# A change to a kernel

A Trainium2 kernel in raw Bass. Each change is traced through the code before it is run; then its result is given, and at the end why.

## The inputs

From the reference program:

~~~python
D_MODEL = 1024
BATCH = 1
SEQ = 256
DEPTH = 1
EPS = 1e-6
ROPE_THETA = 500000.0
ROPE_FRACTION = 4
ROT_HEAD_DIM = 64
ROPE_DIM = ROT_HEAD_DIM // ROPE_FRACTION
Q_BLOCK = 128
MAX_POS_OFFSET = 2048
DA_HEADS = 4
DA_QK_DIM = 64
DA_V_DIM = 2 * DA_QK_DIM
DA_WIDTH = DA_HEADS * DA_V_DIM
DS_HEADS = 8
DS_KV_HEADS = 2
DS_HEAD_DIM = 64
DS_WIDTH = DS_HEADS * DS_HEAD_DIM
IDX_HEADS = 8
IDX_DIM = 64
TOPK_MAX = 256
MEM_TOKENS = 256
MEM_HEADS = 4
MEM_HEAD_DIM = 128
MEM_WIDTH = MEM_HEADS * MEM_HEAD_DIM
PEER_HEADS = 8
PEER_N_KEYS = 128
PEER_N_EXPERTS = PEER_N_KEYS * PEER_N_KEYS
PEER_QUERY_DIM = 128
PEER_HALF = PEER_QUERY_DIM // 2
PEER_TOPK = 16
PEER_CHUNK = 128
DA_Q_COLS = DA_HEADS * 2 * DA_QK_DIM
DA_K_COLS = DA_HEADS * 2 * DA_QK_DIM
DA_V_COLS = DA_WIDTH
DS_Q_COLS = DS_WIDTH
DS_K_COLS = DS_KV_HEADS * DS_HEAD_DIM
DS_V_COLS = DS_KV_HEADS * DS_HEAD_DIM
IX_Q_COLS = IDX_HEADS * IDX_DIM
IX_K_COLS = IDX_DIM
IX_W_COLS = IDX_HEADS
GATE_COLS = 2 * D_MODEL
def setup_inputs(seed=0):
    out = dict(first_inputs(seed))
    for name, value in second_inputs(seed + 1).items():
        if name != "x":
            out[name + "_2"] = value
    return out
def setup_inputs(seed=0):
    import zlib
    import numpy as np
    out = dict(_drawn_inputs(seed))
    spreads = {}
    factors = {'da_subln_g': 3.205,
     'gate_bias': 5.436,
     'norm_mem_g': 8.0,
     'mem_kv_norm_g': 6.952,
     'norm_ffn_g': 2.803,
     'ffn_conv_b_2': 8.0,
     'ple_gate_norm_2': 5.828,
     'rw_a0_2': 4.268,
     'rw_k_k_2': 3.586,
     'rw_k_a_2': 2.727,
     'rw_ln_w_2': 3.106,
     'rw_ln_b_2': 8.0,
     'mla_q_norm_2': 8.0,
     'mla_kv_norm_2': 4.988}
    for name, (base, spread) in spreads.items():
        noise = np.random.default_rng([zlib.crc32(name.encode()), seed]).standard_normal(out[name].shape)
        drawn = base * np.exp(spread * noise) if base else spread * noise
        out[name] = __import__('jax').numpy.asarray(drawn.astype(out[name].dtype))
    for name, factor in factors.items():
        out[name] = (out[name] * factor).astype(out[name].dtype)
    return out
~~~

## The kernel

This version passes the check below. Parts that the changes do not touch are left out, as marked.

~~~python
import math
from contextlib import ExitStack, contextmanager
import numpy as np
import concourse.bass as bass
from concourse import mybir
F32 = mybir.dt.float32
I32 = mybir.dt.int32
U32 = mybir.dt.uint32
F32R = mybir.dt.float32r
BF16 = mybir.dt.bfloat16
ALU = mybir.AluOpType
ACT = mybir.ActivationFunctionType
# ... lines 13 to 17 left out
DC = D // P
# ... lines 19 to 23 left out
RING = 4
# ... lines 25 to 186 left out
class Kernel:
    def __init__(self, nc, ctx, dram, out):
# ... lines 189 to 201 left out
        self.bank = [ctx.enter_context(nc.psum_tensor(f"bank{i}", [P, 512], F32)) for i in range(8)]
# ... lines 203 to 212 left out
        self.consts_landed = ctx.enter_context(nc.semaphore("consts_landed"))
# ... lines 214 to 332 left out
    def raw(self, h):
        g, odd = h // 2, h % 2
        if self.of("mla_uq", g):
            whole = self.ring[:, g % RING, :].rearrange("p (b f) -> p b f", f=P)
            return whole[:, :, 64:96] if odd else whole[:, :, 0:64]
        if self.of("mla_uk", g):
            whole = self.ring[:, g % RING, :].rearrange("p (i j f) -> p j i f", i=2, f=P)
            return whole[:, 2 * odd:2 * odd + 2, :, 0:64]
# ... lines 341 to 358 left out
    def stand_in(self, to, count):
        zeros = self.consts[:, CONST_AT["up_strict"], 0:1].broadcast_to([P, T])
        for _ in range(count):
            self.nc.tensor.matmul(to[:, 0:T], self.const("ident"), zeros, start=True, stop=True)
# ... lines 363 to 389 left out
    def segment(self, jobs, gated=None, also=None, bring=None, after=None, whole=None, beside=None,
                gates=None, also_landed=None, turn=0, before=None, bases=None, followed=False, rest=0):
# ... lines 392 to 433 left out
        joins = len(units) if beside is None else next(
            u for u, unit in enumerate(units) if unit.block == GROUP_AT[beside.at] * BLK)
        b0 = units[joins].block // HALF + HALF + beside.late if beside is not None else s1
        stop = s1
        if beside is not None and beside.until is not None:
            stop = GROUP_AT[beside.until] * BLK // HALF - AHEAD - 3
        norms = [(s, start + 1, unit) for s, _, _, start, unit, _ in sources if isinstance(s, Normed)]
        brief = beside is not None and units[0].chunks < DC
        if beside is not None and len(norms) > 1:
# ... lines 443 to 453 left out
        summed = [self.bank[6 if s is also or i and beside is not None else 7][:, 0:T]
# ... lines 455 to 485 left out
        for u, h in parts:
            if u < joins:
                bank = len(room) % (6 if norms or before is not None else 8)
            else:
                bank = sum(joins <= v for v, _ in room) % len(beside.banks)
                bank = beside.banks[bank]
# ... lines 492 to 574 left out
        if whole is not None:
            duties += [(units[0].end + 6 + c, 4, "whole", c) for c in range(norms[0][0].chunks)]
# ... lines 577 to 580 left out
        if beside is not None:
            duties += [(h + 2, 2, "beside dve", h) for h in range(b0, stop)]
            duties += [(h + 3, 2, "beside act", h) for h in range(b0, stop)]
# ... lines 584 to 646 left out
        def share(h):
            if beside is None:
                return 0
            return beside.count * min(h - b0 + 1, stop - b0) // (stop - b0)
# ... lines 651 to 656 left out
        def on_pe(pe):
            seen = 0
            others = beside.pe(pe) if beside is not None else None
# ... lines 660 to 808 left out
            if rest:
# ... lines 810 to 813 left out
                self.stand_in(self.bank[7], rest)
        state = {"kept": False, "inputs": 0, "folds": 0, "act": None, "dve": None}
        def on_act(act, kind, what):
# ... lines 817 to 835 left out
            elif kind == "beside act":
                state["act"] = state["act"] or beside.act(act)
# ... lines 838 to 916 left out
        def on_dve(dve, kind, what):
# ... lines 918 to 941 left out
            elif kind == "beside dve":
                state["dve"] = state["dve"] or beside.dve(dve)
# ... lines 944 to 990 left out
            elif kind == "whole":
# ... lines 992 to 994 left out
                nc.vector.scalar_tensor_tensor(
                    out=whole[:, what, :], in0=norm.source[:, what, :],
# ... lines 997 to 1089 left out
        bank = [b[:, :].rearrange("p (c t) -> p c t", c=2) for b in banks]
# ... lines 1091 to 1313 left out
    def attention_steps(self, tag, groups, work, kept, stat, places, fill=None, lam=None):
# ... lines 1315 to 1334 left out
        def pe_steps(pe):
# ... lines 1336 to 1369 left out
            for i in range(count):
                if i < n:
                    score(i)
                if lam is None and fill is not None and 1 <= i < 5:
                    self.stand_in(self.bank[face_at], 2)
# ... lines 1375 to 1451 left out
    def attention(self, groups, work, kept, fill, before, keys_dealt=()):
# ... lines 1453 to 1470 left out
    def first_mixer(self):
# ... lines 1472 to 1508 left out
        beside = in_turn(together(first, self.choose_steps(qi, ki, tm, sel, idx, stat[:, 200:216], 2)),
# ... lines 1510 to 1512 left out
        beside.at, beside.banks = "gates", (0, 1)
        mix = self.segment([("mix_fm", "fm", h, turned),
# ... lines 1515 to 1518 left out
                           beside=beside, also_landed=(self.consts_landed, 16), before=tables)
        self.run([tables, mix])
        mixed = self.at(8 * T, 8)
        both = work
# ... lines 1523 to 1676 left out
    def peer_scores(self):
# ... lines 1678 to 1684 left out
        self.products([("peer_q", "fm", Normed(x, "norm_ffn_g"), lambda n, c: q[:, n:n + c, :])],
                      bring=(keys, self.dram["sub_keys"]), whole=hn, rest=5)
# ... lines 1687 to 1708 left out
    def expert_scores(self, sc, at):
# ... lines 1710 to 1726 left out
        with nc.Block(no_gpsimd_drain=True) as block:
# ... lines 1728 to 1791 left out
            def _(dve):
# ... lines 1793 to 1798 left out
                whole = -(-made // halves)
                for h in range(made, whole * halves):
                    self.split_low(dve, first + AHEAD + h)
                assert whole <= free_from
# ... lines 1803 to 1806 left out
                for it in range(whole, free_from + 3):
# ... lines 1808 to 1824 left out
    def choose_experts(self, dve, sc, at, chosen):
# ... lines 1826 to 1837 left out
        def best(four, some, of):
# ... lines 1839 to 1844 left out
            for rest in (0, 8):
                part = slice(rest, rest + 8)
# ... lines 1847 to 1857 left out
                for values, scores, _ in four if not rest else []:
# ... lines 1859 to 2153 left out
    def mla(self, segments):
# ... lines 2155 to 2172 left out
        beside = self.key_rope_steps(down[:, 5, :], k, cos, sin, self.at(64 * T, 1)[:, 0, :], 5)
        beside.at, beside.banks, beside.late = "mla_uk", (0, 1, 2, 3), 2
        b = self.segment([("mla_uq", "heads", cq, (Pairs(q, 1), turned)),
                          ("mla_uk", "twos", ckv, Pairs(k, 2)),
                          ("mla_uv", "tm", ckv, lambda h, n, c: v[:, h, n * P:(n + c) * P])],
                         beside=beside, turn=5, before=a, bases=[2 * DC, 2 * DC + 3], rest=4)
        after = b
        flat = self.at(62 * T, 2, 512)
        masks = [self.const("causal_add"), work[:, 6, :]]
        groups = []
        for b in range(TT):
            n = (b + 1) * P
            for half in range(2):
                groups.append(([(q[0:96, h, b * P:n], k[0:96, h, 0:n], n, 96 ** -0.5, masks[b],
                                 [v[:, j, 64 * h:64 * h + 64] for j in range(b + 1)], 5 + half,
                                 64 * (h % 8)) for h in range(8 * half, 8 * half + 8)],
                               out[:, 4 * half:4 * half + 4, b * P:n]))
        dealt = [(self.counter(s), 2) for s in ("turned_act", "turned_dve")]
        beside.dealt = [s for s, _ in dealt]
        self.run([*segments, a, after,
                  self.attention(groups, work, [flat[:, i, :] for i in range(2)], "causal", after, dealt)])
        return out
    def key_rope_steps(self, one, keys, cos, sin, part, bank):
        nc = self.nc
        spun, halfway, roped = (self.counter(s) for s in ("key_spun", "key_swung", "key_roped"))
        count = 6
        def pe_steps(pe):
            for i in range(count):
                if i == 0:
                    nc.tensor.matmul(self.bank[bank][:, 0:T], self.const("rot_2"), one, start=True,
                                     stop=True).then_inc(spun.up(), 1)
                yield
        def dve_steps(dve):
            for i in range(count):
                if i == 0:
                    dve.wait_ge(spun.sem, spun.at(1))
                    nc.vector.tensor_tensor(part, self.bank[bank][:, 0:T], sin, ALU.mult)
                    nc.vector.tensor_tensor(one, one, cos, ALU.mult).then_inc(halfway.up(), 1)
                if i == 1:
                    dve.wait_ge(halfway.sem, halfway.at(1))
                    nc.vector.tensor_tensor(one, one, part, ALU.add).then_inc(roped.up(), 1)
                if i in (3, 5):
                    dve.wait_ge(roped.sem, roped.at(1))
                    nc.vector.tensor_copy(keys[64:96, 4 * i - 8:4 * i - 4, :],
                                          one[64:96, :].unsqueeze(1).broadcast_to([32, 4, T]))\
                        .then_inc(steps.dealt[1].up(), 1)
                yield
        def act_steps(act):
            for i in range(count):
                if i in (2, 4):
                    act.wait_ge(roped.sem, roped.at(1))
                    some = keys[64:96, 4 * i - 8:4 * i - 4, :]
                    nc.scalar.activation(some, one[64:96, :].unsqueeze(1).broadcast_to([32, 4, T]),
                                         ACT.Copy).then_inc(steps.dealt[0].up(), 1)
                yield
        steps = Steps(count, pe_steps, act_steps, dve_steps)
        return steps
    def hybrid(self):
        nc = self.nc
        x, hn = self.x, self.hn
        free = [0]
        def place(chunks, width=T):
            at = free[0]
            free[0] += chunks * width
            assert free[0] <= HYBRID_ROOM - 2 * T
            return self.at(at, chunks, width)
        out, rw = place(8), place(15)
        gate, bonus, rt = place(4), place(4), place(4)
        at, bt, kt, ends = place(4), place(4), place(4), place(16, 4)
        v_tm, folded, centre = place(TT, 512), place(7, L), place(1, P)
        v, work = place(TT, 512), place(16, 3 * P)
        start = free[0]
        mixed, keep, lora = place(15), place(1, 16)[:, 0, :], place(8)
        qk = place(8)
        h = Twice(x, "final_norm_g", "attn_norm_2.0",
                  work.rearrange("p a b -> p (a b)")[:, 0:8 * T].rearrange("p (c t) -> p c t", t=T))
        bent = self.counter("lora_inputs_bent")
        mixing = self.mixing_steps(rw, mixed, keep, bent)
        mixing.at, mixing.until, mixing.banks = "hyb_fm", "lora", (0, 1, 2, 3, 4, 5)
        self.products([("hyb_rw", "fm", h, lambda n, c: rw[:, n:n + c, :]),
                       ("hyb_fm", "fm", h, lambda n, c: qk[:, n:n + c, :]),
                       ("hyb_v", "tm", h, lambda h, n, c: v[:, h, n * P:(n + c) * P]),
                       ("lora", "fm", Held(mixed[:, 12:13, :], bent.sem, bent.at(1)),
# ... lines 2256 to 2262 stand in the diff
        tm = [self.at(8 * T + n * TT * 512, TT, 512) for n in range(3)] + [v_tm]
        inverse, qb, qk_ = place(16, L), place(16, L), place(16, L)
        tnv, ta, gain = place(TT, 512), place(16, L), place(4)
        size = place(1, 16)[:, 0, :]
        slots = [place(16, L) for _ in range(3)]
        slots += [hn[:, n:n + 4, :].rearrange("p c (m i) -> p (c m) i", i=L) for n in (0, 4)]
        self.recurrence(at, bt, kt, rt, tm, inverse, qb, qk_, tnv, ta, slots, folded, bonus, gate, gain,
                        ends, size, v, work, out[:, 0:4, :], out[:, 4:8, :])
        return out
    def mixing_steps(self, rw, mixed, keep, bent):
        nc = self.nc
        ready, faded, done = (self.counter(s) for s in ("output_ready", "tokens_faded", "tokens_mixed"))
        order = [12, 13, 14] + list(range(12))
        count = len(order) + 3
        mu = self.params[:, PARAM_AT["rw_mu_2"]:PARAM_AT["rw_mu_2"] + 15]
        def pe_steps(pe):
            for _ in range(count):
                yield
        def act_steps(act):
            for i in range(count):
                if i == 0:
                    act.wait_ge(ready.sem, ready.at(1))
                if i < len(order):
                    c = order[i]
                    nc.scalar.activation(mixed[:, c, :], rw[:, c, :], ACT.Copy,
                                         scale=keep[:, c:c + 1]).then_inc(faded.up(), 1)
                if i == count - 2:
                    act.wait_ge(done.sem, done.at(3))
                    nc.scalar.activation(mixed[0:64, 12, :], mixed[0:64, 12, :], ACT.Tanh)\
                        .then_inc(bent.up(), 1)
                if i == count - 1:
                    nc.scalar.activation(mixed[:, 13:15, :], mixed[:, 13:15, :], ACT.Sigmoid)\
                        .then_inc(bent.up(), 1)
                yield
        def dve_steps(dve):
            for i in range(count):
                if i == 0:
                    nc.vector.tensor_scalar(keep[:, 0:15], mu, -1.0, 1.0, ALU.mult, ALU.add)\
                        .then_inc(ready.up(), 1)
                if 0 <= i - 1 < len(order):
                    c = order[i - 1]
                    dve.wait_ge(faded.sem, faded.at(i))
                    nc.vector.scalar_tensor_tensor(
                        out=mixed[:, c, 1:T], in0=rw[:, c, 0:T - 1], scalar=mu[:, c:c + 1],
                        in1=mixed[:, c, 1:T], op0=ALU.mult, op1=ALU.add).then_inc(done.up(), 1)
                yield
        return Steps(count, pe_steps, act_steps, dve_steps)
    def branches(self, q, k, work, mixed, lora, bonus, rt, at, bt, kt, ends, v_tm, spare,
                 folded, centre):
        nc = self.nc
        W = 3 * P
        H = 8
        C = math.exp(-0.5)
        r_, k_, v_ = mixed[:, 0:4, :], mixed[:, 4:8, :], mixed[:, 8:12, :]
        sw, a = lora[:, 0:4, :], lora[:, 4:8, :]
        cum, kk, reset, grow = spare[:, 0:4, :], spare[:, 4:8, :], spare[:, 8, :], spare[:, 9:13, :]
        size = spare[:, 13, 0:16]
        by_head, by_token = self.spread_views(rt)
        z_, l_ = (lambda h: work[:, h, :]), (lambda h: work[:, 8 + h, :])
        names = ("dense_scored", "scores_kept", "softplus_parts", "exps_made", "gates_open",
                 "weights_made", "squares_ready", "square_sums_ready", "mean_ready", "root_ready",
                 "values_spread", "sizes_used", "short_sums", "turned", "turned_act", "turned_dve")
        (scored, zs, soft, eased, opened, raised, squared, ready, shrunk, rooted, spread, used, decay,
         turned, kept_act, kept_dve) = (self.counter(s) for s in names)
        decays = self.counter("choice_made")
        with nc.Block(no_gpsimd_drain=True) as block:
            @block.tensor
            def _(pe):
                def score(h):
                    r, c = 64 * (h % 2), h // 2
                    if h >= 4:
                        pe.wait_ge(soft.sem, soft.at(h - 3))
                    bank = self.bank[h % 4]
                    keep, own = self.const("ident"), self.const("strict_add")
                    nc.tensor.matmul(bank[:, 0:P], keep, own, start=True, stop=False)
                    nc.tensor.matmul(bank[:, 0:P], k[r:r + 64, c, 0:P], q[r:r + 64, c, 0:P],
                                     start=False, stop=True)
                    nc.tensor.matmul(bank[:, P:T], k[r:r + 64, c, 0:P], q[r:r + 64, c, P:T],
                                     start=True, stop=True)
                    nc.tensor.matmul(bank[:, T:W], keep, own, start=True, stop=False)
                    nc.tensor.matmul(bank[:, T:W], k[r:r + 64, c, P:T], q[r:r + 64, c, P:T],
# ... lines 2344 to 2349 stand in the diff
                    for c in range(4):
                        ins = nc.tensor.matmul(self.bank[5 + t][:, c * P:(c + 1) * P],
                                               v_[:, c, t * P:(t + 1) * P], centre, start=True,
                                               stop=True)
# ... lines 2354 to 2366 stand in the diff
                    nc.scalar.activation(sw[:, c, :], sw[:, c, :], ACT.Sigmoid,
                                         bias=self.param("rw_w0_2", c)).then_inc(opened.up(), 1)
                for c in range(4):
                    nc.scalar.activation(a[:, c, :], a[:, c, :], ACT.Sigmoid,
                                         bias=self.param("rw_a0_2", c)).then_inc(opened.up(), 1)
                for h in range(H):
                    act.wait_ge(scored.sem, scored.at(h + 1))
                    bank = self.bank[h % 4][:, 0:W]
                    nc.scalar.activation(z_(h), bank, ACT.Copy, scale=64 ** -0.5).then_inc(zs.up(), 1)
                    nc.scalar.activation(l_(h), bank, ACT.Abs, scale=64 ** -0.5).then_inc(soft.up(), 1)
                    if h == 3:
                        act.wait_ge(turned.sem, turned.at(1))
                        nc.scalar.activation(v_tm[:, 0, :], self.bank[5][:, :], ACT.Copy)\
                            .then_inc(kept_act.up(), 1)
                        act.wait_ge(shrunk.sem, shrunk.at(1))
                        self.wide_root(size, by_head).then_inc(rooted.up(), 1)
                        act.wait_ge(decay.sem, decay.at(1))
                        nc.scalar.activation(grow, cum, ACT.Exp, scale=C)
                        nc.scalar.activation(at, at, ACT.Exp, scale=-C).then_inc(decays.up(), 1)
                act.wait_ge(spread.sem, spread.at(1))
                nc.scalar.activation(rt, cum, ACT.Exp, scale=-C).then_inc(decays.up(), 1)
                for h in range(H):
                    act.wait_ge(soft.sem, soft.at(h + 1))
                    nc.scalar.activation(l_(h), l_(h), ACT.Exp, scale=-1.0).then_inc(eased.up(), 1)
                for j in range(2):
                    r, own = slice(64 * j, 64 * j + 64), CONST_AT["up_strict"]
                    nc.scalar.activation(folded[r, 0:6, :], self.consts[r, own:own + 6, r], ACT.Copy)
                    nc.scalar.activation(folded[r, 6, :], self.const("ident")[r, r], ACT.Copy)
            @block.vector
            def _(dve):
                link = self.chain(dve, "dve")
                for c in range(4):
                    nc.vector.tensor_scalar(kk[:, c, :], k_[:, c, :], self.param("rw_k_k_2", c), None,
                                            ALU.mult).then_inc(raised.up(), 1)
                nc.vector.scalar_tensor_tensor(out=centre, in0=self.const("head_ones"),
                                               scalar=-1.0 / 64, in1=self.const("ident"),
                                               op0=ALU.mult, op1=ALU.add)
                dve.wait_ge(raised.sem, raised.at(4))
                nc.vector.tensor_tensor(bt, kk, kk, ALU.mult).then_inc(squared.up(), 1)
                link(nc.vector.memset(reset, 1.0))
                link(nc.vector.memset(reset.rearrange("p (n l) -> p n l", l=L)[:, :, 0:1], 0.0))
                dve.wait_ge(opened.sem, opened.at(4))
                for c in range(4):
                    ins = nc.vector.tensor_tensor_scan(out=cum[:, c, :], data0=reset,
                                                       data1=sw[:, c, :], initial=0.0,
                                                       op0=ALU.mult, op1=ALU.add)
                    ins.then_inc(raised.up(), 1)
                dve.wait_ge(ready.sem, ready.at(1))
                link(nc.vector.tensor_scalar(size, self.bank[7][:, 0:16], 1e-24, None, ALU.max))
                nc.vector.reciprocal(size, size).then_inc(shrunk.up(), 1)
                dve.wait_ge(raised.sem, raised.at(8))
                nc.vector.tensor_tensor(at, cum, sw, ALU.subtract).then_inc(decay.up(), 1)
                dve.wait_ge(turned.sem, turned.at(2))
                nc.vector.tensor_copy(v_tm[:, 1, :], self.bank[6][:, :]).then_inc(kept_dve.up(), 1)
                dve.wait_ge(opened.sem, opened.at(8))
                for c in range(4):
                    link(nc.vector.tensor_scalar(kt[:, c, :], a[:, c, :], -1.0,
                                                 self.param("rw_k_a_2", c), ALU.add, ALU.mult))
                    link(nc.vector.scalar_tensor_tensor(out=k_[:, c, :], in0=kt[:, c, :], scalar=1.0,
                                                        in1=k_[:, c, :], op0=ALU.add, op1=ALU.mult))
                dve.wait_ge(decay.sem, decay.at(1))
                for c in range(4):
                    ins = nc.vector.scalar_tensor_tensor(
                        out=sw[:, c, :], in0=r_[:, c, :], scalar=self.param("rw_r_k_2", c),
                        in1=k_[:, c, :], op0=ALU.mult, op1=ALU.mult)
                ins.then_inc(squared.up(), 1)
                dve.wait_ge(spread.sem, spread.at(1))
                for s, bank in self.banks(5):
                    ins = nc.vector.tensor_tensor(kk[:, s, :], kk[:, s, :], bank, ALU.mult)
                ins.then_inc(used.up(), 1)
                dve.wait_ge(used.sem, used.at(1))
                link(nc.vector.tensor_tensor(bt, kk, a, ALU.mult))
                dve.wait_ge(decays.sem, decays.at(1))
                link(nc.vector.tensor_tensor(bt, bt, grow, ALU.mult))
                link(nc.vector.tensor_tensor(kt, k_, grow, ALU.mult))
                link(nc.vector.scalar_tensor_tensor(
                    out=at.rearrange("p c t -> p (c t)"), in0=kk.rearrange("p c t -> p (c t)"),
                    scalar=-1.0, in1=at.rearrange("p c t -> p (c t)"), op0=ALU.mult, op1=ALU.mult))
                dve.wait_ge(decays.sem, decays.at(2))
                link(nc.vector.tensor_copy(ends[:, :, 0].rearrange("p (c n) -> p c n", c=4),
# ... lines 2447 to 2480 left out
    def recurrence(self, at, bt, kt, rt, tm, W, qb, qk, tnv, ta, slots, folded, bonus, gate, gain,
# ... lines 2482 to 2619 left out
        with nc.Block(no_gpsimd_drain=True) as block:
            @block.tensor
            def _(pe):
# ... lines 2623 to 2643 left out
                    nc.tensor.matmul(bank[r, P:T], vh(1), w[:, T:wide], start=False, stop=True).then_inc(mixes.up(), 1)
                for n, (make, _, _) in enumerate(steps):
                    for b in range(4):
                        if n in pairs and b % 2:
                            continue
                        if b == 2 and 0 <= n - 3 < heads:
                            suffix(n - 3)
                        if b == 2 and 0 <= n - 6 < heads:
                            mix(n - 6)
                        latest = b + (1 if n in pairs else 0)
                        if n:
                            pe.wait_ge(kept.sem, kept.at(4 * (n - 1) + latest + 1))
                        if n - 1 in by_act:
                            pe.wait_ge(seconds.sem, seconds.at(seconds_by(n - 1, latest)))
                        if n == 3 and b == 0:
                            pe.wait_ge(stood.sem, stood.at(4))
                        if n == 8 and b == 0:
                            pe.wait_ge(stood.sem, stood.at(6))
                            bank_free(pe)
                        for ins in make(b) if n in pairs else [make(b)]:
                            ins.then_inc(made.up(), 1)
                    for j, (i, t) in enumerate(turns.get(n, [])):
                        for c in range(4):
                            ins = nc.tensor.transpose(
                                self.bank[4 + j][:, c * P:(c + 1) * P],
                                sources[i][:, c, t * P:(t + 1) * P], self.const("ident"))
                        ins.then_inc(turned.up(), 1)
                    if n == 5:
                        pe.wait_ge(stood.sem, stood.at(6))
                        spread_positions(pe, self.bank[5][:, 0:T])
                def hold(chunks):
                    last = {}
                    for c in range(4):
                        for p in range(2):
                            for n in chunks:
                                t, r = n // 2, rows[n % 2]
                                each = slice(64 * (2 * c + p), 64 * (2 * c + p) + 64)
                                to = quarter(4 + n, 0)[rows[p], c, :]
                                nc.tensor.matmul(to, b_tm[r, t, each], tnv[r, t, each], start=True,
                                                 stop=False)
                                last[n] = nc.tensor.matmul(to, k_tm[r, t, each], v_tm[r, t, each],
                                                           start=False, stop=True)
                    for n in chunks:
                        last[n].then_inc(held.up(), 1)
                def within(t):
                    for h in range(8):
                        each, m = slice(64 * h, 64 * h + 64), 4 * (2 * t + h % 2) + h // 2
                        for r in rows:
                            to = self.bank[t][r, each]
                            nc.tensor.matmul(to, qb[r, m, :], tnv[r, t, each], start=True, stop=False)
                            ins = nc.tensor.matmul(to, qk[r, m, :], v_tm[r, t, each], start=False,
                                                   stop=True)
                    ins.then_inc(inside.up(), 1)
                def move(n):
                    for c in range(4):
                        for r in rows:
                            ins = nc.tensor.matmul(quarter(7, T * (n - 1))[r, c, :], C[r, 4 * n + c, :],
                                                   state[n - 1][r, c, :], start=True, stop=True)
                    ins.then_inc(chained.up(), 1)
                def read(n):
                    for c in range(4):
                        for p in range(2):
                            ins = nc.tensor.matmul(quarter(2 + p, T * (n // 2))[rows[n % 2], c, :],
                                                   rt[rows[p], c, L * n:L * n + L],
                                                   state[n - 1][rows[p], c, :], start=True, stop=True)
                    ins.then_inc(outside.up(), 1)
                pe.wait_ge(kept.sem, kept.at(4 * (done - 1) + 2))
                pe.wait_ge(seconds.sem, seconds.at(seconds_by(by_act[-1], 3)))
                pe.wait_ge(taken.sem, taken.at(heads // 2))
                hold((0, 1))
                within(0)
                pe.wait_ge(kept.sem, kept.at(4 * (done - 1) + 4))
                hold((2,))
                pe.wait_ge(moved.sem, moved.at(1))
                move(1)
                read(1)
                within(1)
                pe.wait_ge(moved.sem, moved.at(2))
                move(2)
                read(2)
# ... lines 2724 to 2729 stand in the diff
                                                  y[:, t, c * P:(c + 1) * P], self.const("ident"))
                    ins.then_inc(turned.up(), 1)
            @block.sync
            def _(sp):
                load(sp)
            @block.scalar
            def _(act):
                for c in range(4):
                    nc.scalar.activation(bonus[:, c, :], bonus[:, c, :], ACT.Identity,
                                         bias=self.param("rw_ln_b_2", c)).then_inc(scaled.up(), 1)
                for h in range(heads):
                    nc.scalar.activation(l_(h), l_(h), ACT.Ln, bias=1.0).then_inc(logged.up(), 1)
                stands = 0
                for n, (_, _, second) in enumerate(steps):
                    for b in range(4) if second is not None else ():
                        act.wait_ge(kept.sem, kept.at(4 * n + b + 1))
                        second(b).then_inc(seconds.up(), 1)
                    for j, (i, t) in enumerate(turns.get(n, [])):
                        stands += 1
                        act.wait_ge(turned.sem, turned.at(stands))
                        nc.scalar.activation(tm[i][:, t, :], self.bank[4 + j][:, :], ACT.Copy)\
                            .then_inc(stood.up(), 1)
                    if 0 <= n - 4 < heads:
                        act.wait_ge(argued.sem, argued.at(n - 4 + 1))
                        nc.scalar.activation(z_(n - 4), z_(n - 4), ACT.Exp).then_inc(expd.up(), 1)
                    if n in (8, 10, 12, 14):
                        c = n // 2 - 4
                        act.wait_ge(mixes.sem, mixes.at(2 * c + 2))
                        nc.scalar.activation(dense[:, c, :], self.bank[4 + c % 2][:, 0:T],
                                             ACT.Copy).then_inc(taken.up(), 1)
                    if n == 4:
                        for c in range(4):
                            nc.scalar.activation(gain[:, c, :], gate[:, c, :], ACT.Copy,
                                                 scale=self.param("rw_ln_w_2", c))\
                                .then_inc(scaled.up(), 1)
                    if n == 12:
                        turn(act)
                        nc.scalar.activation(self.small[:, T:T + 1], self.const("ones")[:, 0:1], ACT.Sqrt)
                for t in range(TT):
                    act.wait_ge(inside.sem, inside.at(t + 1))
                    nc.scalar.activation(y[:, t, :], self.bank[t][:, :], ACT.Copy)\
                        .then_inc(inside_kept.up(), 1)
                for t in range(TT):
                    act.wait_ge(joined.sem, joined.at(t + 1))
                    nc.scalar.activation(squares[:, t, :], y[:, t, :], ACT.Square)\
                        .then_inc(squared.up(), 1)
                    act.wait_ge(sized.sem, sized.at(t + 1))
                    some_sizes = size[:, 8 * t:8 * t + 8]
                    nc.scalar.activation(some_sizes, some_sizes, ACT.Sqrt).then_inc(rooted.up(), 1)
            @block.vector
            def _(dve):
                self.dve_wait = dve.wait_ge
                link = self.chain(dve, "dve")
                tables = table_steps(dve, self.bank[5][:, 0:T])
                for n, (_, take, _) in enumerate(steps):
                    for b in range(4):
                        dve.wait_ge(made.sem, made.at(4 * n + b + 1))
                        take(b).then_inc(kept.up(), 1)
                        if b == 0 and 0 <= n - 1 < heads:
                            h = n - 1
                            dve.wait_ge(logged.sem, logged.at(h + 1))
                            nc.vector.scalar_tensor_tensor(out=l_(h), in0=z_(h), scalar=0.0, in1=l_(h),
                                                           op0=ALU.max, op1=ALU.add)\
                                .then_inc(logs.up(), 1)
                        if b == 2 and 0 <= n - 4 < heads:
                            h = n - 4
                            dve.wait_ge(summed.sem, summed.at(h + 1))
                            nc.vector.tensor_tensor(z_(h), z_(h), self.bank[6 + h % 2][:, 0:wide],
                                                    ALU.subtract).then_inc(argued.up(), 1)
                        if n == 4 and b == 3 or n >= 6 and b % 2:
                            next(tables, None)
                        if n in (3, 5) and b == 3:
                            half = slice(n - 3, n - 1)
                            dve.wait_ge(scaled.sem, scaled.at(4))
                            nc.vector.tensor_tensor(bonus[:, half, :], bonus[:, half, :],
                                                    gate[:, half, :], ALU.mult)
                for _ in tables:
                    pass
                def end(n):
                    each = ends[:, :, 0].rearrange("p (c n) -> p c n", c=4)[:, :, n:n + 1]
# ... lines 2810 to 2985 left out
        both = g["ffn_w_in_2"][l].reshape(D, 2, FC // 2, 2 * P)[:, ::-1].transpose(0, 2, 1, 3)
# ... lines 2987 to 3031 left out
~~~

## The check

Each version is built for the chip and then run in the instruction-level simulator with its race detector on. The run must end, and the outputs must be finite and agree with the reference within bounds. A version can fail by a data race, a semaphore race, a deadlock, NaN or inf, wrong values, a read of memory that it has not written, or a refusal by the build. The simulator fills memory that was never written with NaN and refuses most reads of bytes that still belong to an earlier tile.

## Change 1, to the kernel above

~~~diff
--- before.py
+++ after.py
@@ -2256,7 +2256,7 @@
                         lambda n, c: lora[:, n:n + c, :]),
                        ("lora_g", "fm", Held(mixed[:, 13:15, :], bent.sem, bent.at(2)),
                         lambda n, c: gate[:, n:n + c, :])],
-                      whole=x, beside=mixing)
+                      whole=x, beside=mixing, rest=4)
         self.branches(qk[:, 0:4, :], qk[:, 4:8, :], work, mixed, lora, bonus, rt, at,
                       bt, kt, ends, v_tm, rw, folded, centre[:, 0, :])
         free[0] = start
@@ -2344,6 +2344,7 @@
                                      start=False, stop=True).then_inc(scored.up(), 1)
                 for h in range(4):
                     score(h)
+                self.stand_in(self.bank[4], 2)
                 pe.wait_ge(squared.sem, squared.at(1))
                 self.token_sums(pe, bt, 7).then_inc(ready.up(), 1)
                 for t in range(TT):
@@ -2354,13 +2355,16 @@
                     ins.then_inc(turned.up(), 1)
                 for h in range(4, H):
                     score(h)
+                self.stand_in(self.bank[4], 2)
                 pe.wait_ge(rooted.sem, rooted.at(1))
                 pe.wait_ge(kept_act.sem, kept_act.at(1))
                 pe.wait_ge(kept_dve.sem, kept_dve.at(1))
                 self.over_heads(pe, by_token, 5).then_inc(spread.up(), 1)
+                self.stand_in(self.bank[4], 3)
                 pe.wait_ge(squared.sem, squared.at(2))
                 pe.wait_ge(used.sem, used.at(1))
                 self.head_sums(pe, sw, 5).then_inc(ready.up(), 1)
+                self.stand_in(self.bank[4], 10)
             @block.scalar
             def _(act):
                 for c in range(4):
@@ -2724,6 +2728,7 @@
                 pe.wait_ge(moved.sem, moved.at(3))
                 read(3)
                 for t in range(TT):
+                    self.stand_in(self.bank[1 + 2 * t], 2 + 2 * t)
                     pe.wait_ge(normed.sem, normed.at(t + 1))
                     for c in range(4):
                         ins = nc.tensor.transpose(self.bank[4 + t][:, c * P:(c + 1) * P],
~~~

### Trace

1. The diff, in order.
 - `hybrid`: `rest=4` makes the segment end in `self.stand_in(self.bank[7], rest)`, four matmuls into bank 7, columns 0:T.
 - `branches`: stand-ins of 2, 2, 3 and 10 matmuls into bank 4, with no wait and no increment.
 - `recurrence`: inside the final `for t in range(TT)`, `stand_in(self.bank[1 + 2 * t], 2 + 2 * t)` ahead of `pe.wait_ge(normed...)`: t=0 gives bank 1 with 2 matmuls, t=1 gives bank 3 with 4 matmuls.

2. Operands. `stand_in` multiplies `const("ident")` by a [P, T] broadcast of one `up_strict` column. T=256, so each output is 1 KiB in a 2 KiB bank, fp32 PSUM, `start=True, stop=True`. The constants are already loaded. Operands are legal, and no semaphore count moves, so no wait total shifts.

3. `rest=4`: is bank 7 still being read at the end of the segment? With norms present, units before the join cycle over 6 banks, and `mixing.banks` is (0..5). Bank 7 or 6 holds the norm sums, needed for the scaling of the products. The guard around the stand-in (lines 810 to 813) is left out. `rest=5` with `whole=hn` and `rest=4` with `beside` use the same branch, though `Twice` is a different source. Nothing printed shows a late reader of bank 7.

4. Bank 4 in `branches`: `score(h)` writes `bank[h % 4]`, banks 0 to 3. The transposing products write `bank[5 + t]`, banks 5 and 6. `token_sums(pe, bt, 7)` takes bank 7. `over_heads(pe, by_token, 5)` and `head_sums(pe, sw, 5)` cover 4*256=1024 columns, banks 5 and 6, and DVE reads `self.banks(5)`. ACT reads `bank[h % 4]` and bank 5. No printed ACT or DVE line reads bank 4. PE matmuls complete in program order by the Trainium skill's TensorE page, so successive writes to bank 4 stay ordered, and `start=True` there clears no open group. The ten trailing matmuls precede the next block's PE work on the same queue. These places close.

5. Bank 1 at t=0. Who else touches it? `within(1)` writes `self.bank[t][r, each]`, all 512 columns, then `ins.then_inc(inside.up(), 1)`, bringing `inside` to 2. ACT then runs `act.wait_ge(inside.sem, inside.at(t + 1))` and `activation(y[:, t, :], self.bank[t][:, :], ACT.Copy).then_inc(inside_kept.up(), 1)`. At t=1 this is a read of all of bank 1.

6. PE after `within(1)`: wait `moved` 2, `move(2)`, `read(2)`, wait `moved` 3, `read(3)`, then the new stand-in into bank 1, columns 0:256. PE has no wait on `inside_kept` here. The next wait, `normed` 1, comes after the stand-in at t=0.

7. Could `moved` 3 carry the ACT read? The ACT block is printed through its end and never increments `moved`, so its source is DVE, whose tail is left out. It would have to wait for `inside_kept` 2, or for a later ACT increment, before giving `moved` 3. The state for n=3 comes from `chained` 2, out of `move(2)`, plus the held sums; neither uses y. The join of token tile 1 needs `read(3)`, which itself waits for `moved` 3, so a whole-tile join cannot come earlier. A join per chunk could wait for `inside_kept` 2 earlier; the printed lines do not show one.

8. Consequence of the overlap: PE writes zeros over columns 0:256 of bank 1 while ACT may be reading it or may not have started. The Trainium skill's PSUM page says a TensorE write and a ScalarE access to one bank and quadrant at once raise a collision, and start order on separate engines is not arbitrated. If ACT is late, y for tokens 128..255 loses heads 0 to 3; if it is early the values survive, but the order is still missing.

9. Bank 3 at t=1: `read(n)` writes `quarter(2 + p, T * (n // 2))`, so bank 3 holds n=1 in columns 0:256 and n=2,3 in 256:512. DVE reads the latter for `joined` 2. PE has passed `normed` 1. Is `joined` 2 before `normed` 1 on DVE? That order is left out. It closes if both joins precede the first normalisation; otherwise it is a second bank conflict.

10. Weighing. The bank 7 and bank 4 stand-ins hold on the printed lines. The write to bank 1 ahead of `normed` 1 is the risky access: ACT's copy of bank 1 is ordered after `within(1)` but nothing printed orders it before the stand-in. A race detector would report this regardless of lucky timing. The forecast is a data race on PSUM bank 1, with the hidden DVE tail the only thing that could rescue it.

Verdict before the run: it fails with a data race (chance of passing: 30 in 100).

### Result

The version failed with a data race.

~~~text
PsumBankConflict: PSUM bank conflict (core 0): PE WRITE(bank1) and the earlier Activation READ(bank1) both use PSUM bank 1, partitions 0-31, and nothing orders them: the earlier instruction is Activation instruction #1570 and engine PE is only synchronized with Activation instructions through #1569.
Prior Instruction I-10516 : ACT Activation wait:S[parts_turned]>=4 out=[dt.float32@hn_set+512:[[2048, 128], [1, 512]]] in=[dt.float32@bank1_set:[[512, 128], [1, 512]], 0, 1, 0] func=ActivationFunctionType.Copy  update:S[outputs_kept]++1
Current Instruction I-10397 :  PE Matmult out=[dt.float32@bank1_set:[[512, 128], [1, 256]]] in=[dt.float32@consts_set+1280:[[2048, 128], [0, 256]], dt.float32@consts_set:[[2048, 128], [1, 128]]] start_tensor_calc=True stop_tensor_calc=True tile_size=(128, 128) tile_position=(0, 0) 
~~~

## Trying a fix

Steps 5 to 8 found it. Activation instruction #1570 is the t=1 copy of bank 1 into `y`; PE, synchronized only through #1569, runs the t=0 stand-in, I-10397. It needs `inside_kept` 2. Step 9's bank 3 doubt is mended too, with `joined` 2.

~~~diff
--- before.py
+++ after.py
@@ -2729,4 +2729,8 @@
                 read(3)
                 for t in range(TT):
+                    if t == 0:
+                        pe.wait_ge(inside_kept.sem, inside_kept.at(2))
+                    else:
+                        pe.wait_ge(joined.sem, joined.at(2))
                     self.stand_in(self.bank[1 + 2 * t], 2 + 2 * t)
                     pe.wait_ge(normed.sem, normed.at(t + 1))
~~~

The first wait puts the ACT copy of bank 1 before the stand-in; it needs only `inside` 2, already issued by PE. The second puts the likely DVE reads of bank 3 before the other stand-in. No count changes. Deadlock would need `joined` 2 to depend on the output transposes, which is unlikely. The left-out DVE tail, or another reader of those banks, is the remaining risk, and a small one. Chance of passing: 89 in 100.

The patched version passed the check.

The run confirms the order for bank 1: `inside_kept` 2 now precedes the t=0 stand-in, which cures the race; the patched version was not run on a chip. The `joined` 2 wait rests on left-out DVE lines. No run tested it alone, so it may be needed or only added order. All stand-ins stay; what is given up is the overlap of the t=0 one with the ACT read awaited.

## Why change 1 failed

The rule is the one on the Trainium skill's PSUM page: a TensorE write and a ScalarE read of one bank and quadrant must be ordered by a semaphore; here, where the PE write follows the read, a wait on PE has to cover the last read.

Before the change this block needed no such wait for bank 1 after `within(1)`. After `within(1)`, PE wrote in the rest of the block only bank 7 in `move`, banks 2 and 3 in `read`, and `self.bank[4 + t]` in the transposes.

A chip could be harmed (not run): an overlap raises `PSUM_COLLISION` and the reader mostly gets wrong data. If the copy came wholly after the stand-in, it would read the zeros written over columns 0 to 255.

The trace in hindsight. The forecast was right. Steps 5 and 6 decided it. The result settles step 7's doubt: `moved` 3 did not carry the second copy.

Step 4 holds: 4*256=1024 fp32 columns fill two banks of 512, so those sums stay in banks 5 and 6, and the patched version keeps the bank 4 stand-ins and passes.

Steps 3, 7 and 9 rest on left-out lines. Step 9's possible bank 3 conflict stays untested: the check stopped at bank 1, and the patched version puts a wait for `joined` 2 ahead of that write, so neither run shows whether the order was already there.

To carry over. When filler matmuls are put ahead of a wait on PE, find the last ACT or DVE reader of the bank they overwrite, and check that a wait already passed on PE covers that very read; the wait that follows the filler does not protect it.
